# A change to a kernel

A Trainium2 kernel in Tile for eight cores. Each change is traced through the code before it is run; then its result is given, and at the end why.

## The inputs

From the reference program:

~~~python
D_MODEL = 2048
BATCH = 1
SEQ = 1024
DEPTH = 1
D_MIX = D_MODEL
POOL_WIDTH = D_MIX // 2
SSM_WIDTH = D_MIX - POOL_WIDTH
POOL_WINDOWS = (2, 4, 8, 16)
N_POOL_GROUPS = len(POOL_WINDOWS)
POOL_GROUP = POOL_WIDTH // N_POOL_GROUPS
SSM_GROUP = 16
N_SSM_GROUPS = SSM_WIDTH // SSM_GROUP
SSM_STATE = 64
PLE_DIM = 256
EPS = 1e-6
DT_MIN = 1e-3
DT_MAX = 1e-1
A_RE_MAX = -1e-4
kernel_name = "hybrid_pool_s5_parallel_heads"
_drawn_inputs = setup_float32
def setup_float32(seed: int = 0) -> dict:
    key = jax.random.key(0)
    ks = jax.random.split(key, 20)
    f32 = jnp.float32
    n = lambda k, shape, s: jax.random.normal(k, shape, f32) * s
    x = jax.random.normal(ks[0], (BATCH, SEQ, D_MODEL), f32)
    p = jax.random.normal(ks[1], (DEPTH, BATCH, SEQ, PLE_DIM), f32)
    norm_gain = 1.0 + n(ks[2], (DEPTH, D_MODEL), 0.02)
    w_in = n(ks[3], (DEPTH, D_MODEL, 2 * D_MIX), D_MODEL ** -0.5)
    w_pool = n(ks[4], (DEPTH, N_POOL_GROUPS, POOL_GROUP, POOL_GROUP), POOL_GROUP ** -0.5)
    pool_scale = 1.0 + n(ks[5], (DEPTH, POOL_WIDTH), 0.02)
    a_re = -0.5 + n(ks[6], (DEPTH, N_SSM_GROUPS, SSM_STATE), 0.01)
    a_im = (math.pi * jnp.arange(SSM_STATE, dtype=f32))[None, None, :] + n(
        ks[7], (DEPTH, N_SSM_GROUPS, SSM_STATE), 0.01)
    log_dt = jax.random.uniform(ks[8], (DEPTH, N_SSM_GROUPS), f32,
                                math.log(DT_MIN), math.log(DT_MAX))
    b_scale = (2.0 * SSM_GROUP) ** -0.5
    b_re = n(ks[9], (DEPTH, N_SSM_GROUPS, SSM_STATE, SSM_GROUP), b_scale)
    b_im = n(ks[10], (DEPTH, N_SSM_GROUPS, SSM_STATE, SSM_GROUP), b_scale)
    c_scale = SSM_STATE ** -0.5
    c_re = n(ks[11], (DEPTH, N_SSM_GROUPS, SSM_GROUP, SSM_STATE), c_scale)
    c_im = n(ks[12], (DEPTH, N_SSM_GROUPS, SSM_GROUP, SSM_STATE), c_scale)
    d_skip = n(ks[13], (DEPTH, SSM_WIDTH), 1.0)
    w_glu = n(ks[14], (DEPTH, SSM_WIDTH, 2 * SSM_WIDTH), SSM_WIDTH ** -0.5)
    w_out = n(ks[15], (DEPTH, D_MIX, D_MODEL), D_MIX ** -0.5)
    w_ple = n(ks[16], (DEPTH, PLE_DIM, D_MODEL), PLE_DIM ** -0.5)
    w_ple_gate = n(ks[17], (DEPTH, D_MODEL, D_MODEL), D_MODEL ** -0.5)
    final_gain = 1.0 + n(ks[18], (D_MODEL,), 0.02)
    return {"x": x, "p": p, "norm_gain": norm_gain, "w_in": w_in, "w_pool": w_pool,
            "pool_scale": pool_scale, "a_re": a_re, "a_im": a_im, "log_dt": log_dt,
            "b_re": b_re, "b_im": b_im, "c_re": c_re, "c_im": c_im, "d_skip": d_skip,
            "w_glu": w_glu, "w_out": w_out, "w_ple": w_ple, "w_ple_gate": w_ple_gate,
            "final_gain": final_gain}
def setup_float32(seed=0):
    import zlib
    import numpy as np
    out = dict(_drawn_inputs(seed))
    spreads = {}
    factors = {'norm_gain': 5.666,
     'pool_scale': 22.026,
     'a_re': 64.0,
     'a_im': 41.92,
     'log_dt': 42.184,
     'b_re': 58.896,
     'b_im': 58.88,
     'c_re': 59.28,
     'c_im': 58.264,
     'final_gain': 8.054,
     'p': 7.946,
     'w_ple': 7.938,
     'w_ple_gate': 8.0}
    for name, (base, spread) in spreads.items():
        noise = np.random.default_rng([zlib.crc32(name.encode()), seed]).standard_normal(out[name].shape)
        drawn = base * np.exp(spread * noise) if base else spread * noise
        out[name] = __import__('jax').numpy.asarray(drawn.astype(out[name].dtype))
    for name, factor in factors.items():
        out[name] = (out[name] * factor).astype(out[name].dtype)
    return out
def setup_inputs():
    return {k: jnp.asarray(v).astype(jnp.bfloat16) for k, v in setup_float32(0).items()}
~~~

## The kernel

This version passes the check below.

~~~python
import math
import numpy as np
from concourse import mybir, bass
from concourse.masks import make_identity
from concourse.libnrt import CoreAddress, get_dma_mask_from_physical, logical_to_physical_core_id
BF = mybir.dt.bfloat16
F32 = mybir.dt.float32
ACT = mybir.ActivationFunctionType
OP = mybir.AluOpType
RG = [list(range(8))]
ALL8 = ("core_a", "core_b", "hbm")
P = 128
MAGIC = 12582912.0
TWO_PI = 2.0 * math.pi
def input_shard_spec():
    return {
        "x": (None, ALL8, None),
        "p": (None, None, ALL8, None),
        "w_pool": (None, ("core_a", "core_b"), None, "hbm"),
        "pool_scale": (None, ALL8),
        "a_re": (None, ALL8, None),
        "a_im": (None, ALL8, None),
        "log_dt": (None, ALL8),
        "b_re": (None, ALL8, None, None),
        "b_im": (None, ALL8, None, None),
        "c_re": (None, ALL8, None, None),
        "c_im": (None, ALL8, None, None),
        "d_skip": (None, ALL8),
        "w_out": (None, None, ALL8),
        "w_ple": (None, None, ALL8),
        "w_ple_gate": (None, None, ALL8),
        "final_gain": (ALL8,),
    }
KEEP = {"w_ssm", "w_pf", "w_sg", "w_pg", "w_gl", "w_o", "w_pe", "w_g", "E1", "E2", "WV", "WS", "TB", "cosR", "sinR", "dec",
        "fg", "tab", "psc_raw", "ident", "mhalf", "F1", "Rk", "dk", "id16", "w_p2", "wpl", "wpT"}
def _core_table():
    t = np.zeros((8, 32), np.float32)
    for r in range(8):
        w = 2 << (r // 2)
        t[r, 0] = 1.0 / w
        for i in range(16):
            t[r, 1 + i] = w / min(i + 1, w)
    return t
def _split(v):
    c1 = np.float32(np.frombuffer(np.uint32(np.float32(v).view(np.uint32) & 0xFFFF0000).tobytes(), np.float32)[0])
    r = v - float(c1)
    c2 = np.float32(np.frombuffer(np.uint32(np.float32(r).view(np.uint32) & 0xFFFF0000).tobytes(), np.float32)[0])
    c3 = np.float32(r - float(c2))
    return float(c1), float(c2), float(c3)
def kernel(tc, ins, outs):
    nc = tc.nc
    out = outs[0]
    V, S, G, T, D = nc.vector, nc.scalar, nc.gpsimd, nc.tensor, nc.sync
    from contextlib import ExitStack
    with ExitStack() as es, ExitStack() as es2:
        pool = es.enter_context(tc.tile_pool(name="sb", bufs=1))
        ps = es.enter_context(tc.tile_pool(name="ps", bufs=1, space=bass.MemoryType.PSUM))
        cur = [pool]
        def sb(shape, dt, name, **kw):
            return (cur[0] if name not in KEEP else pool).tile(shape, dt, name=name, **kw)
        def acc(name):
            return ps.tile([P, 1024], F32, name=name, tag="acc", bufs=2)
        def sm(name, shape=None, dt=F32):
            return ps.tile(shape or [P, 512], dt, name=name, tag="sm", bufs=4)
        hn = [sb([P, 8, 512], BF, f"hn{q}") for q in range(4)]
        pT = sb([P, 2, 8, 128], BF, "pT")
        xc = sb([P, 8, 256], BF, "xc")
        gall = [sb([P, 8, 8, 128], BF, "gall")]
        yaall = [sb([P, 8, 512], BF, f"yaall{h}") for h in range(2)]
        yball = [sb([P, 8, 512], BF, f"yball{h}") for h in range(2)]
        hall = hn
        fin = [yaall[0], yball[0], yaall[1], yball[1]]
        fsm = [sb([P, 8, 2], F32, f"fsm{q}") for q in range(4)]
        shared = [*hn, pT, xc, *gall, *yaall, *yball, *fsm]
        early = ExitStack()
        cur[0] = early.enter_context(tc.tile_pool(name="early", bufs=1))
        es2.enter_context(tc.manual_schedule())
        SYNC = mybir.DependencyInfo(mybir.DependencyClass.Sync, mybir.DependencyReason.DATA)
        x_sb = sb([P, 2048], BF, "x_sb")
        for i in range(2):
            D.dma_start(out=x_sb[:, i * 1024:(i + 1) * 1024], in_=ins["x"][0, :, i * 1024:(i + 1) * 1024])
        one = sb([P, 1], F32, "one")
        V.memset(one[:], 1.0)
        dummy = sb([P, 1], F32, "dummy")
        S.activation(dummy[:], one[:], ACT.Exp)
        pidS = D.partition_id()
        w_in = ins["w_in"]
        def wslice(pid, blk, n, g=False, lo=0, nk=16):
            off = (pid >> 1) * 256 if g else pid * 128 + blk * 1024
            return w_in[0, lo * P:(lo + nk) * P, bass.ds(off, n)].rearrange("(k p) c -> p k c", p=P)
        ldt = sb([P, 8], BF, "ldt")
        S.dma_start(out=ldt[:], in_=ins["log_dt"][0, :].partition_broadcast(P))
        a_raw = sb([8, 2, 2, 64], BF, "a_raw")
        for i, nm in enumerate(("a_re", "a_im")):
            S.dma_start(out=a_raw[:, i, :, :], in_=ins[nm][0, :, :].unsqueeze(1).to_broadcast([8, 2, 64]))
        gn_raw = sb([16, 128], BF, "gn_raw")
        S.dma_start(out=gn_raw[:], in_=ins["norm_gain"][0, :].rearrange("(k p) -> k p", p=P))
        ident = sb([P, P], BF, "ident")
        make_identity(nc, ident[:])
        mhalf = sb([P, 1], F32, "mhalf")
        G.memset(mhalf[:], -0.5)
        c_raw = sb([P, 2, 2, 64], BF, "c_raw")
        b_raw = sb([P, 2, 8, 16], BF, "b_raw")
        for i, nm in enumerate(("c_re", "c_im")):
            G.dma_start(out=c_raw[:, i, :, :], in_=ins[nm][0, :, :, :].rearrange("g c n -> (g c) n").unsqueeze(1).to_broadcast([P, 2, 64]))
        for i, nm in enumerate(("b_re", "b_im")):
            for h in range(2):
                G.dma_start(out=b_raw[h * 64:(h + 1) * 64, i, :, :], in_=ins[nm][0, :, :, :].rearrange("g n c -> n g c"))
        w_ssm = sb([P, 16, 128], BF, "w_ssm", tag="wB")
        D.dma_start(out=w_ssm[:], in_=wslice(pidS, 2, 128))
        w_sg = sb([P, 16, 128], BF, "w_sg")
        D.dma_start(out=w_sg[:, 0:8], in_=wslice(pidS, 3, 128, lo=0, nk=8))
        dsk = sb([16, 8], BF, "dsk")
        D.dma_start(out=dsk[:], in_=ins["d_skip"][0, :].rearrange("(g c) -> c g", c=16))
        id16 = sb([16, 16], F32, "id16")
        TB = sb([P, 8, 128], BF, "TB")
        with tc.collective(replica_groups=RG, shared_outs=[t[:] for t in shared], sems=21) as cc:
            sems = list(cc.sems)
            def bcast(dst, src, sem, pat="R p f -> S p R f", a2a=False, wait=True, **kw):
                k = {"rearrange": pat} if a2a else {"repeat": pat}
                return cc.remote_dma_broadcast_einops(dst, src, remote_sem=sem, **k, **kw)
            ss = sb([P, 2], F32, "ss")
            junk = sb([P, 1024], BF, "junk", tag="ta")
            junk2 = sb([P, 1024], BF, "junk2", tag="tb")
            dt = sb([P, 8], F32, "dt")
            S.activation(dt[:], ldt[:], ACT.Exp)
            S.activation(junk[:], x_sb[:, 0:1024], ACT.Square, accum_out=ss[:, 0:1])
            aps = sm("aps", [P, 2, 8], BF)
            for i in range(2):
                T.transpose(aps[:, i, :], a_raw[:, i, :, :].rearrange("g h n -> g (h n)"), ident[:8, :8])
            lam_re = sb([P, 8], F32, "lam_re")
            lam_im = sb([P, 8], F32, "lam_im")
            V.tensor_scalar(lam_re[:], aps[:, 0, :], -1e-4, None, OP.min)
            V.tensor_copy(lam_im[:], aps[:, 1, :])
            Ad = sb([P, 8], F32, "Ad")
            ang = sb([P, 8], F32, "ang")
            V.tensor_mul(Ad[:], lam_re[:], dt[:])
            V.tensor_mul(ang[:], lam_im[:], dt[:])
            V.scalar_tensor_tensor(junk2[:], x_sb[:, 1024:2048], 1.0, x_sb[:, 1024:2048], OP.mult, OP.mult, accum_out=ss[:, 1:2])
            ms = sb([P, 1], F32, "ms")
            V.tensor_scalar(ms[:], ss[:, 0:1], ss[:, 1:2], None, OP.add)
            V.tensor_scalar(ms[:], ms[:], 1.0 / 2048, 1e-6, OP.mult, OP.add)
            rstd = sb([P, 1], F32, "rstd")
            G.tensor_tensor(rstd[:], ms[:], mhalf[:], OP.pow)
            tau = sb([P, 4, 8, 9], F32, "tau")
            G.iota(tau[:], [[0, 4], [0, 8], [1, 9]], base=0, channel_multiplier=0, allow_small_or_imprecise_dtypes=True)
            kio = sb([P, 8, 128], F32, "kio", tag="tc")
            G.iota(kio[:], [[0, 8], [1, 128]], base=0, channel_multiplier=0, allow_small_or_imprecise_dtypes=True)
            nrd = sb([P, 8], F32, "nrd")
            red = sb([P, 8], F32, "red")
            frac = sb([P, 8], F32, "frac")
            f8 = sb([P, 8], F32, "f8")
            n8 = sb([P, 8], F32, "n8")
            c1, c2, c3 = _split(TWO_PI)
            V.tensor_scalar(nrd[:], ang[:], 1.0 / TWO_PI, MAGIC, OP.mult, OP.add)
            V.tensor_scalar(nrd[:], nrd[:], MAGIC, None, OP.subtract)
            V.scalar_tensor_tensor(red[:], nrd[:], -c1, ang[:], OP.mult, OP.add)
            xn = sb([P, 2048], BF, "xn")
            gain = sb([P, 16], F32, "gain")
            gps = sm("gps", [P, 16], BF)
            T.transpose(gps[:], gn_raw[:], ident[:16, :16])
            xt = []
            for q in range(4):
                V.tensor_scalar(xn[:, q * 512:(q + 1) * 512], x_sb[:, q * 512:(q + 1) * 512], rstd[:, 0:1], None, OP.mult)
                if q == 0:
                    V.tensor_copy(gain[:], gps[:])
                tp = sm(f"xt{q}", [P, 4, 128], BF)
                for i in range(4):
                    kt = q * 4 + i
                    T.transpose(tp[:, i, :], xn[:, kt * 128:(kt + 1) * 128], ident[:])
                xt.append(tp)
            ht = [sb([P, 512], BF, f"ht{q}") for q in range(4)]
            def evac(q):
                if q % 2 == 0:
                    return V.tensor_mul(ht[q][:].rearrange("p (i t) -> p i t", i=4), xt[q][:], gain[:, q * 4:q * 4 + 4].unsqueeze(2).to_broadcast([P, 4, 128]))
                for i in range(4):
                    r = S.activation(ht[q][:, i * 128:(i + 1) * 128], xt[q][:, i, :], ACT.Copy, scale=gain[:, q * 4 + i:q * 4 + i + 1])
                return r
            def send(q):
                inc = bcast(hn[q][:], ht[q][:], sems[q])
                cc.wait_inc(sems[q], inc, acquire=[hn[q][:]])
            evac(0)
            ev1 = evac(1)
            V.scalar_tensor_tensor(red[:], nrd[:], -c2, red[:], OP.mult, OP.add)
            V.scalar_tensor_tensor(red[:], nrd[:], -c3, red[:], OP.mult, OP.add)
            V.tensor_scalar(frac[:], red[:], 1.0 / TWO_PI, None, OP.mult)
            send(0)
            mg_in = sb([P, 8, 9], F32, "mg_in")
            V.tensor_mul(mg_in[:], tau[:, 0, :, :], Ad[:].unsqueeze(2).to_broadcast([P, 8, 9]))
            V.tensor_scalar(f8[:], frac[:], 8.0, None, OP.mult)
            V.tensor_scalar(n8[:], f8[:], MAGIC, MAGIC, OP.add, OP.subtract)
            V.tensor_sub(f8[:], f8[:], n8[:])
            mag = sb([P, 8, 9], F32, "mag")
            S.activation(mag[:], mg_in[:], ACT.Exp)
            S.activation(dummy[:], mag[:, 0, 0:1], ACT.Silu)
            send(1)
            evac(2)
            send(2)
            ev3 = evac(3)
            G.tensor_mul(kio[:], kio[:], f8[:].unsqueeze(2).to_broadcast([P, 8, 128]))
            send(3)
            inc = bcast(xc[:], x_sb[:], sems[5], "R p (S c) -> S p R c", a2a=True)
            cc.wait_inc(sems[5], inc, acquire=[xc[:]])
            kr = sb([P, 8, 128], F32, "kr", tag="td")
            G.tensor_scalar(kr[:], kio[:], MAGIC, MAGIC, OP.add, OP.subtract)
            G.tensor_sub(kio[:], kio[:], kr[:])
            cps = sm("cps", [P, 2, 128], BF)
            for i in range(2):
                T.transpose(cps[:, i, :], c_raw[:, i].rearrange("p h n -> p (h n)"), ident[:])
            cT = sb([P, 2, 8, 16], F32, "cT")
            ld = D.dma_start(out=w_sg[:, 8:16], in_=wslice(pidS, 3, 128, lo=8, nk=8))
            tc.add_manual_dep(ld.ins, ev3.ins.name, SYNC)
            w_p2 = sb([P, 16, 256], BF, "w_p2", tag="wA")
            ld = D.dma_start(out=w_p2[:], in_=wslice(pidS, 0, 256, True))
            tc.add_manual_dep(ld.ins, ev3.ins.name, SYNC)
            wpl = sb([P, 2, 128], BF, "wpl")
            D.dma_start(out=wpl[:], in_=ins["w_pool"][0, 0, :, :].rearrange("(k p) c -> p k c", p=P))
            p_sb = sb([P, 256], BF, "p_sb")
            D.dma_start(out=p_sb[:], in_=ins["p"][0, 0, :, :])
            psc_raw = sb([P, 1], BF, "psc_raw")
            D.dma_start(out=psc_raw[:], in_=ins["pool_scale"][0, :].rearrange("(p o) -> p o", o=1))
            fg = sb([P, 256], BF, "fg")
            D.dma_start(out=fg[:], in_=ins["final_gain"][:].partition_broadcast(P))
            w_pg = sb([P, 16, 128], BF, "w_pg")
            D.dma_start(out=w_pg[:], in_=wslice(pidS, 1, 128))
            def proj(dst, w, q):
                for h in range(2):
                    for i in range(4):
                        kt = q * 4 + i
                        T.matmul(dst[:, h * 512:(h + 1) * 512], lhsT=w[:, kt, :],
                                 rhs=hn[q][:, 4 * h:4 * h + 4, i * 128:(i + 1) * 128],
                                 start=(kt == 0), stop=(kt == 15))
            a_s = acc("a_s")
            a_g = acc("a_g")
            ph = sb([P, 4], F32, "ph")
            for i, (lo, hi) in enumerate(((0.25, 0.5), (0.5, 0.75), (0.25, 0.0), (0.5, 0.25))):
                V.memset(ph[0:64, i:i + 1], lo)
                V.memset(ph[64:128, i:i + 1], hi)
            th1 = sb([P, 2, 8], F32, "th1")
            th2 = sb([P, 2, 8], F32, "th2")
            V.tensor_scalar(th1[:, 0], frac[:], 0.25, None, OP.add)
            V.tensor_copy(th1[:, 1], frac[:])
            V.tensor_scalar(th2[:], th1[:], MAGIC, MAGIC, OP.add, OP.subtract)
            V.tensor_sub(th1[:], th1[:], th2[:])
            sc = sb([P, 2, 8], F32, "sc")
            S.activation(sc[:], th1[:], ACT.Sin, scale=6.283185)
            tt = sb([P, 4, 8, 9], F32, "tt")
            t2 = sb([P, 4, 8, 9], F32, "t2")
            V.tensor_mul(tt[:], tau[:], frac[:].unsqueeze(1).unsqueeze(3).to_broadcast([P, 4, 8, 9]))
            V.tensor_add(tt[:], tt[:], ph[:].unsqueeze(2).unsqueeze(3).to_broadcast([P, 4, 8, 9]))
            V.tensor_scalar(t2[:], tt[:], MAGIC, MAGIC, OP.add, OP.subtract)
            V.tensor_sub(tt[:], tt[:], t2[:])
            cs4 = sb([P, 4, 8, 9], F32, "cs4")
            S.activation(cs4[:], tt[:], ACT.Sin, scale=6.283185)
            nre = sb([P, 8], F32, "nre")
            nim = sb([P, 8], F32, "nim")
            den = sb([P, 8], F32, "den")
            tq = sb([P, 8], F32, "tq")
            tr = sb([P, 8], F32, "tr")
            qre = sb([P, 8], F32, "qre")
            qim = sb([P, 8], F32, "qim")
            V.tensor_mul(den[:], lam_re[:], lam_re[:])
            V.tensor_mul(tq[:], lam_im[:], lam_im[:])
            V.tensor_mul(nre[:], sc[:, 0], mag[:, :, 1])
            V.tensor_mul(nim[:], sc[:, 1], mag[:, :, 1])
            V.tensor_add(den[:], den[:], tq[:])
            V.tensor_scalar(nre[:], nre[:], 1.0, None, OP.subtract)
            V.reciprocal(den[:], den[:])
            V.tensor_mul(qre[:], nre[:], lam_re[:])
            V.tensor_mul(tq[:], nim[:], lam_im[:])
            V.tensor_mul(qim[:], nim[:], lam_re[:])
            V.tensor_mul(tr[:], nre[:], lam_im[:])
            V.tensor_add(qre[:], qre[:], tq[:])
            V.tensor_sub(qim[:], qim[:], tr[:])
            V.tensor_mul(qre[:], qre[:], den[:])
            V.tensor_mul(qim[:], qim[:], den[:])
            V.tensor_mul(cs4[:], cs4[:], mag[:].unsqueeze(1).to_broadcast([P, 4, 8, 9]))
            Y1 = sb([P, 8, 8], F32, "Y1")
            Y2 = sb([P, 8, 8], F32, "Y2")
            ty = sb([P, 8, 8], F32, "ty")
            tz = sb([P, 8, 8], F32, "tz")
            qreb = qre[:].unsqueeze(2).to_broadcast([P, 8, 8])
            qimb = qim[:].unsqueeze(2).to_broadcast([P, 8, 8])
            V.tensor_mul(Y1[:], cs4[:, 2, :, 0:8], qreb)
            V.tensor_mul(ty[:], cs4[:, 3, :, 0:8], qimb)
            V.tensor_mul(Y2[:], cs4[:, 3, :, 0:8], qreb)
            V.tensor_mul(tz[:], cs4[:, 2, :, 0:8], qimb)
            V.tensor_add(Y1[:], Y1[:], ty[:])
            V.tensor_sub(Y2[:], Y2[:], tz[:])
            F1 = sb([P, 8, 8, 16], BF, "F1")
            f1a = sb([P, 8, 8, 16], F32, "f1a", tag="ta")
            f1b = sb([P, 8, 8, 16], F32, "f1b", tag="tb")
            for j in range(8):
                V.tensor_mul(f1a[:, :, j, :], b_raw[:, 0], Y1[:, :, 7 - j:8 - j].to_broadcast([P, 8, 16]))
                (V if j < 3 else G).tensor_mul(f1b[:, :, j, :], b_raw[:, 1], Y2[:, :, 7 - j:8 - j].to_broadcast([P, 8, 16]))
            V.tensor_copy(cT[:].rearrange("p i g c -> p i (g c)"), cps[:])
            V.tensor_add(F1[:], f1a[:], f1b[:])
            S.activation(one[:], one[:], ACT.Copy)
            sinR = sb([P, 1024], BF, "sinR")
            cosR = sb([P, 1024], BF, "cosR")
            S.activation(sinR[:], kio[:].rearrange("p g k -> p (g k)"), ACT.Sin, scale=6.283185)
            hpi = sb([P, 1], F32, "hpi")
            V.memset(hpi[:], math.pi / 2)
            S.activation(kr[:], kio[:], ACT.Abs)
            S.activation(cosR[:], kr[:].rearrange("p g k -> p (g k)"), ACT.Sin, scale=-6.283185, bias=hpi[:])
            dec = sb([P, 8, 128], F32, "dec")
            V.tensor_copy(dec[:], mag[:, :, 8:9].to_broadcast([P, 8, 128]))
            V.memset(dec[:, :, 0:1], 0.0)
            warm = sm("warm")
            for i in range(7):
                T.matmul(warm[:], lhsT=ident[:], rhs=xn[:, 0:512], start=True, stop=True)
            proj(a_s, w_ssm, 0)
            proj(a_g, w_sg, 0)
            proj(a_s, w_ssm, 1)
            proj(a_s, w_ssm, 2)
            proj(a_s, w_ssm, 3)
            proj(a_g, w_sg, 1)
            WV = sb([P, 8, 128], BF, "WV")
            WS = sb([P, 8, 128], BF, "WS")
            wvp = sm("wvp", [P, 8, 128], BF)
            for g in range(8):
                T.transpose(wvp[:, g, :], F1[:, g].rearrange("p j c -> p (j c)"), ident[:])
            S.activation(WV[:], wvp[:], ACT.Copy)
            S.activation(WS[:, :, 0:64], wvp[:, :, 64:128], ACT.Copy)
            S.activation(WS[:, :, 64:128], wvp[:, :, 0:64], ACT.Copy, scale=-1.0)
            E1 = sb([P, 8, 9, 16], BF, "E1")
            E2 = sb([P, 8, 9, 16], BF, "E2")
            e1 = sb([P, 8, 9, 16], F32, "e1", tag="ta")
            e2 = sb([P, 8, 9, 16], F32, "e2", tag="tb")
            cre = cT[:, 0].unsqueeze(2).to_broadcast([P, 8, 9, 16])
            cim = cT[:, 1].unsqueeze(2).to_broadcast([P, 8, 9, 16])
            X1 = cs4[:, 0].unsqueeze(3).to_broadcast([P, 8, 9, 16])
            X2 = cs4[:, 1].unsqueeze(3).to_broadcast([P, 8, 9, 16])
            V.tensor_mul(e1[:], cre, X1)
            G.tensor_mul(e2[:], cim, X2)
            e3 = sb([P, 8, 9, 16], F32, "e3", tag="te")
            e4 = sb([P, 8, 9, 16], F32, "e4", tag="tf")
            G.tensor_mul(e4[:], cim, X1)
            V.tensor_add(E1[:], e1[:], e2[:])
            V.tensor_mul(e3[:], cre, X2)
            make_identity(nc, id16[:])
            dkf = sb([16, 8], F32, "dkf")
            dk = sb([16, 8, 16], F32, "dk")
            G.tensor_copy(dkf[:], dsk[:])
            G.tensor_mul(dk[:], id16[:].unsqueeze(1).to_broadcast([16, 8, 16]), dkf[:].unsqueeze(2).to_broadcast([16, 8, 16]))
            V.tensor_sub(E2[:], e3[:], e4[:])
            G.memset(TB[:], 0.0)
            pp = sm("pp", [P, 2, 128], BF)
            for i in range(2):
                T.transpose(pp[:, i, :], p_sb[:, i * 128:(i + 1) * 128], ident[:])
            pt_s = sb([P, 256], BF, "pt_s")
            S.copy(pt_s[:], pp[:].rearrange("p a b -> p (a b)"))
            inc = bcast(pT[:], pt_s[:].rearrange("p (a t) -> p a t", a=2), sems[4], "R p a t -> S p a R t")
            cc.wait_inc(sems[4], inc, acquire=[pT[:]])
            pidG = G.partition_id()
            tab_d = nc.inline_tensor(_core_table(), name="core_tab")
            tab = sb([P, 32], F32, "tab")
            G.dma_start(out=tab[:], in_=tab_d[bass.ds(pidG, 1), :].squeeze(0).partition_broadcast(P))
            early.close()
            cur[0] = es2.enter_context(tc.tile_pool(name="late", bufs=1, reuse_waits="tile"))
            us = sb([P, 1024], BF, "us", tag="zb")
            S.copy(us[:, 0:512], a_s[:, 0:512])
            V.tensor_copy(us[:, 512:1024], a_s[:, 512:1024])
            proj(a_g, w_sg, 2)
            tk = sm("tk", [P, 8, 128], BF)
            ut = sb([P, 8, 8, 16], BF, "ut", tag="zc")
            for j in range(8):
                T.transpose(tk[:, j, :], us[:, bass.ds(j, 128, 8)], ident[:])
            V.tensor_copy(ut[:].rearrange("p g j c -> p j g c"), tk[:].rearrange("p j (g c) -> p j g c", g=8))
            xT = [sb([P, 1024], BF, f"xT{ct}") for ct in range(2)]
            for ct in range(2):
                xp = sm("xp", [P, 8, 128], BF)
                for R in range(8):
                    T.transpose(xp[:, R, :], xc[:, R, ct * 128:(ct + 1) * 128], ident[:])
                S.copy(xT[ct][:].rearrange("p (j k) -> p k j", j=8), xp[:].rearrange("p r (k j) -> p (r k) j", j=8))
            up = sm("up", [P, 8, 128], BF)
            for g in range(8):
                T.transpose(up[:, g, :], ut[:, g].rearrange("p j c -> p (j c)"), ident[:])
            U = sb([P, 8, 128], BF, "U")
            V.tensor_copy(U[:], up[:])
            zb = sb([P, 1024], BF, "zb", tag="zb")
            zc = sb([P, 8, 128], BF, "zc", tag="zc")
            zs = sb([P, 8, 128], BF, "zs")
            m1 = sb([P, 1024], F32, "m1", tag="m1")
            m2 = sb([P, 1040], F32, "m2", tag="m2")
            for h in range(2):
                vp = sm("vp")
                vs = sm("vs")
                for g4 in range(4):
                    g = h * 4 + g4
                    T.matmul(vp[:, g4 * 128:(g4 + 1) * 128], lhsT=WV[:, g, :], rhs=U[:, g, :], start=True, stop=True)
                    T.matmul(vs[:, g4 * 128:(g4 + 1) * 128], lhsT=WS[:, g, :], rhs=U[:, g, :], start=True, stop=True)
                sl = slice(h * 512, (h + 1) * 512)
                V.tensor_mul(m1[:, sl], vp[:], cosR[:, sl])
                V.tensor_mul(m2[:, sl], vs[:], sinR[:, sl])
                V.tensor_add(m1[:, sl], m1[:, sl], m2[:, sl])
                V.tensor_tensor_scan(zb[:, sl], dec[:, 4 * h:4 * h + 4, :].rearrange("p g k -> p (g k)"), m1[:, sl], 0.0, OP.mult, OP.add)
                V.tensor_mul(zc[:, 4 * h:4 * h + 4].rearrange("p g k -> p (g k)"), zb[:, sl], cosR[:, sl])
                (G if h == 0 else V).tensor_mul(zs[:, 4 * h:4 * h + 4].rearrange("p g k -> p (g k)"), zb[:, sl], sinR[:, sl])
            wpT = sb([P, 2, 2048], BF, "wpT", tag="wC")
            for kq in range(4):
                fp = sm("fp", [P, 2, 512], BF)
                for i in range(4):
                    for c in range(2):
                        kt = kq * 4 + i
                        T.transpose(fp[:, c, i * 128:(i + 1) * 128], w_p2[:, kt, c * 128:(c + 1) * 128], ident[:])
                S.copy(wpT[:, :, kq * 512:(kq + 1) * 512], fp[:])
            proj(a_g, w_sg, 3)
            Rk = sb([16, 8, 128], BF, "Rk")
            for hf in range(2):
                kp = sm("kp", [16, 4, 128])
                for g4 in range(4):
                    g = hf * 4 + g4
                    T.matmul(kp[:, g4, :], lhsT=F1[:, g, 7, :], rhs=E1[:, g, 0:8, :].rearrange("p t c -> p (t c)"), start=True, stop=True)
                gs = slice(hf * 4, hf * 4 + 4)
                V.tensor_add(Rk[:, gs, 0:16], kp[:, :, 0:16], dk[:, gs, :])
                S.copy(Rk[:, gs, 16:128], kp[:, :, 16:128])
            for j in range(8):
                D.dma_start(out=TB[j * 16:(j + 1) * 16, :, j * 16:128], in_=Rk[:, :, 0:(8 - j) * 16])
            sgs = sb([P, 1024], BF, "sgs")
            for h in range(2):
                S.activation(sgs[:].rearrange("p (j k) -> p k j", j=8)[:, 64 * h:64 * h + 64, :],
                             a_g[:, h * 512:(h + 1) * 512].rearrange("p (k j) -> p k j", j=8), ACT.Silu)
            cs = sb([P, 16 + 1024], F32, "cs", tag="m2")
            ones = sb([P, 1024], BF, "ones")
            G.memset(ones[:], 1.0)
            G.memset(cs[:, 0:16], 0.0)
            w_pf = sb([P, 16, 128], BF, "w_pf")
            for kq in range(4):
                fp2 = sm("fp2", [P, 4, 128])
                for i in range(4):
                    kt = kq * 4 + i
                    for c in range(2):
                        T.matmul(fp2[:, i, :], lhsT=wpT[:, c, kt * 128:(kt + 1) * 128], rhs=wpl[:, c, :], start=(c == 0), stop=(c == 1))
                S.copy(w_pf[:, kq * 4:(kq + 1) * 4, :], fp2[:])
            w_gl = sb([P, 8, 2, 128], BF, "w_gl", tag="wB")
            for i in range(2):
                D.dma_start(out=w_gl[:, :, i, :], in_=ins["w_glu"][0, :, bass.ds(pidS * 128 + i * 1024, 128)].rearrange("(k p) c -> p k c", p=P))
            w_pe = sb([P, 2, 256], BF, "w_pe")
            D.dma_start(out=w_pe[:], in_=ins["w_ple"][0, :, :].rearrange("(k p) c -> p k c", p=P))
            w_o = sb([P, 16, 256], BF, "w_o", tag="wC")
            D.dma_start(out=w_o[:], in_=ins["w_out"][0, :, :].rearrange("(k p) c -> p k c", p=P))
            w_g = sb([P, 16, 256], BF, "w_g", tag="wA")
            D.dma_start(out=w_g[:], in_=ins["w_ple_gate"][0, :, :].rearrange("(k p) c -> p k c", p=P))
            a_p = acc("a_p")
            for q in range(4):
                proj(a_p, w_pf, q)
            tot = []
            def ssm_out(h):
                yp = sm("yp")
                for g4 in range(4):
                    g = h * 4 + g4
                    b0 = g4 * 128
                    T.matmul(yp[:, b0:b0 + 128], lhsT=TB[:, g, :], rhs=U[:, g, :], start=True, stop=False)
                    T.matmul(yp[:, b0 + 1:b0 + 128], lhsT=E1[:, g, 1:9, :].rearrange("p t c -> p (t c)"), rhs=zc[:, g, 0:127], start=False, stop=False)
                    T.matmul(yp[:, b0 + 1:b0 + 128], lhsT=E2[:, g, 1:9, :].rearrange("p t c -> p (t c)"), rhs=zs[:, g, 0:127], start=False, stop=True)
                for g4 in range(4):
                    g = h * 4 + g4
                    gl = sb([P, 128], BF, f"gl{g}")
                    S.activation(gl[:], yp[:, g4 * 128:g4 * 128 + 128], ACT.Gelu_apprx_tanh)
                    tot.append(bcast(gall[0][g * 16:(g + 1) * 16], gl[:].rearrange_multi_partition("(j c) k -> j c k", c=16), sems[6], "R j c k -> S c j R k"))
            ssm_out(0)
            ssm_out(1)
            cc.wait_inc(sems[6], sum(tot), acquire=[t[:] for t in gall])
            psc = sb([P, 1], F32, "psc")
            V.tensor_copy(psc[:], psc_raw[:])
            V.tensor_tensor_scan(cs[:, 16:], ones[:], a_p[:], 0.0, OP.mult, OP.add)
            pidV = V.partition_id()
            win = sb([P, 1024], F32, "win", tag="m1")
            V.tensor_sub(win[:], cs[:, 16:], cs[:, bass.ds(nc.s_assert_within(16 - (1 << ((pidV >> 1) + 1)), 0, 14), 1024)])
            V.tensor_mul(win[:, 0:16], win[:, 0:16], tab[:, 1:17])
            V.scalar_tensor_tensor(win[:], win[:], tab[:, 0:1], a_p[:], OP.mult, OP.subtract)
            a_q = acc("a_q")
            for q in range(4):
                proj(a_q, w_pg, q)
            pgs = sb([P, 1024], BF, "pgs")
            for h in range(2):
                S.activation(pgs[:, h * 512:(h + 1) * 512], a_q[:, h * 512:(h + 1) * 512], ACT.Silu)
            ya = sb([P, 1024], BF, "ya")
            V.scalar_tensor_tensor(ya[:].rearrange("p (j k) -> p k j", j=8), win[:].rearrange("p (k j) -> p k j", j=8), psc[:, 0:1],
                                   pgs[:].rearrange("p (k j) -> p k j", j=8), OP.mult, OP.mult)
            inc = sum(bcast(yaall[h][:], ya[:, h * 512:(h + 1) * 512], sems[7]) for h in range(2))
            cc.wait_inc(sems[7], inc, acquire=[t[:] for t in yaall])
            ple = sb([P, 8, 256], BF, "ple")
            for b in range(0, 8, 2):
                pp_ = sm("plep", [P, 2, 256])
                for i in range(2):
                    for k2 in range(2):
                        T.matmul(pp_[:, i, :], lhsT=pT[:, k2].rearrange("p r t -> p (r t)")[:, bass.ds(b + i, 128, 8)], rhs=w_pe[:, k2, :], start=(k2 == 0), stop=(k2 == 1))
                S.activation(ple[:, b:b + 2, :], pp_[:], ACT.Copy, scale=0.5)
            th = sb([P, 1024], F32, "th", tag="m1")
            tg = sb([P, 1040], F32, "tg", tag="m2")
            for h in range(2):
                ag = acc(f"ag{h}")
                for ct in (1, 0):
                    for R in range(8):
                        T.matmul(ag[:, ct * 512:ct * 512 + 512], lhsT=w_gl[:, R, ct, :], rhs=gall[0][:, 4 * h:4 * h + 4, R, :],
                                 start=(R == 0), stop=(R == 7))
                sl = slice(h * 512, (h + 1) * 512)
                S.activation(th[:, sl], ag[:, 512:1024], ACT.Tanh, scale=0.5)
                V.scalar_tensor_tensor(tg[:, sl], th[:, sl], 1.0, ag[:, 0:512], OP.add, OP.mult)
                yb = sb([P, 512], BF, f"yb{h}")
                V.scalar_tensor_tensor(yb[:], tg[:, sl], 0.5, sgs[:, sl], OP.mult, OP.mult)
                inc = bcast(yball[h][:], yb[:], sems[8 + h])
                cc.wait_inc(sems[8 + h], inc, acquire=[yball[h][:]])
            hnat = sb([P, 8, 256], BF, "hnat")
            for h in range(2):
                hT = sb([P, 2, 512], BF, f"hT{h}")
                for ct in range(2):
                    o_ = sm(f"ao{h}{ct}")[:]
                    for R in range(8):
                        T.matmul(o_, lhsT=w_o[:, R, ct * 128:(ct + 1) * 128], rhs=yaall[h][:, R, :], start=(R == 0), stop=False)
                    for R in range(8):
                        T.matmul(o_, lhsT=w_o[:, 8 + R, ct * 128:(ct + 1) * 128], rhs=yball[h][:, R, :], start=False, stop=(R == 7))
                    V.tensor_add(hT[:, ct, :], o_, xT[ct][:, h * 512:(h + 1) * 512])
                inc = sum(bcast(hall[2 * h + ct][:], hT[:, ct, :], sems[10 + h]) for ct in range(2))
                cc.wait_inc(sems[10 + h], inc, acquire=[hall[2 * h + ct][:] for ct in range(2)])
                hp = sm("hp", [P, 4, 256], BF)
                for b in range(4):
                    for ct in range(2):
                        T.transpose(hp[:, b, ct * 128:(ct + 1) * 128], hT[:, ct, b * 128:(b + 1) * 128], ident[:])
                V.tensor_copy(hnat[:, 4 * h:4 * h + 4, :], hp[:])
            def gate(q):
                fs = sb([P, 2, 256], BF, f"fs{q}")
                sqs = sb([P, 2], F32, f"sqs{q}")
                for i in range(2):
                    b = q * 2 + i
                    gp = sm("gp", [P, 256])
                    for R in range(8):
                        for ct in range(2):
                            T.matmul(gp[:], lhsT=hall[2 * (b // 4) + ct][:, R, (b % 4) * 128:(b % 4 + 1) * 128], rhs=w_g[:, R * 2 + ct, :],
                                     start=(R == 0 and ct == 0), stop=(R == 7 and ct == 1))
                    t_ = cur[0].tile([P, 256], F32, name="t_", bufs=2)
                    S.activation(t_[:], gp[:], ACT.Tanh, scale=0.5)
                    V.scalar_tensor_tensor(t_[:], t_[:], 1.0, ple[:, b, :], OP.add, OP.mult)
                    V.tensor_add(t_[:], t_[:], hnat[:, b, :])
                    j_ = cur[0].tile([P, 256], BF, name="j_", bufs=2)
                    S.activation(j_[:], t_[:], ACT.Square, accum_out=sqs[:, i:i + 1])
                    V.tensor_mul(fs[:, i, 0:256], t_[:], fg[:])
                for arm in tc.SwitchCoreId([mybir.EngineType.Pool], n=128):
                    rank = arm.logical % 8
                    root = logical_to_physical_core_id(arm.logical - rank, 0)
                    to = CoreAddress.from_physical(root)
                    masks = [get_dma_mask_from_physical(logical_to_physical_core_id(arm.logical - rank + r, 0), root) for r in range(8)]
                    cc.remote_dma(fin[q][:, rank, :], fs[:].rearrange("p a b -> p (a b)"), remote_sem=sems[12 + q],
                                  pid=to.pnc, routing_id=to.rid, dma_engine_mask=masks[rank])
                    if rank == 0:
                        cc.wait_inc(sems[12 + q], sum(bin(m).count("1") for m in masks), acquire=[fin[q][:]])
                inc2 = bcast(fsm[q][:], sqs[:], sems[16 + q])
                cc.wait_inc(sems[16 + q], inc2, acquire=[fsm[q][:]])
            def finish(q):
                fv = fin[q][:].rearrange("p r (b c) -> p r b c", b=2)
                for i in range(2):
                    b = q * 2 + i
                    st = cur[0].tile([P, 1], F32, name="st", bufs=2)
                    V.reduce_sum(st[:], fsm[q][:, :, i], axis=mybir.AxisListType.X)
                    V.tensor_scalar(st[:], st[:], 1.0 / 2048, 1e-6, OP.mult, OP.add)
                    G.tensor_tensor(st[:], st[:], mhalf[:], OP.pow)
                    ob = cur[0].tile([P, 8, 256], BF, name="ob", bufs=2)
                    V.tensor_scalar(ob[:], fv[:, :, i, :], st[:, 0:1], None, OP.mult)
                    D.dma_start(out=out[0, bass.ds(b, 128, 8), :], in_=ob[:].rearrange("p r c -> p (r c)"))
            for q in range(4):
                gate(q)
                if q:
                    finish(q - 1)
            finish(3)
~~~

## The check

Each version is built for the chip and then run in the instruction-level simulator with its race detector on. The run must end, and the outputs must be finite and agree with the reference within bounds. A version can fail by a data race, a semaphore race, a deadlock, NaN or inf, wrong values, a read of memory that it has not written, or a refusal by the build. The simulator fills memory that was never written with NaN and refuses most reads of bytes that still belong to an earlier tile. Tile gives a tile its slot at its first write; tiles of one tag take their slots in the order in which the code first writes them, while other ready work may be reordered; a deadlock over slots is found when the kernel is built.

## Change 1, to the kernel above

~~~diff
--- before.py
+++ after.py
@@ -542,22 +542,23 @@
                     root = logical_to_physical_core_id(arm.logical - rank, 0)
                     to = CoreAddress.from_physical(root)
                     masks = [get_dma_mask_from_physical(logical_to_physical_core_id(arm.logical - rank + r, 0), root) for r in range(8)]
-                    cc.remote_dma(fin[q][:, rank, :], fs[:].rearrange("p a b -> p (a b)"), remote_sem=sems[12 + q],
-                                  pid=to.pnc, routing_id=to.rid, dma_engine_mask=masks[rank])
+                    for dst, src in ((fin[q][:, rank, :], fs[:].rearrange("p a b -> p (a b)")), (fsm[q][:, rank, :], sqs[:])):
+                        cc.remote_dma(dst, src, remote_sem=sems[12 + q], pid=to.pnc, routing_id=to.rid, dma_engine_mask=masks[rank])
                     if rank == 0:
-                        cc.wait_inc(sems[12 + q], sum(bin(m).count("1") for m in masks), acquire=[fin[q][:]])
-                inc2 = bcast(fsm[q][:], sqs[:], sems[16 + q])
-                cc.wait_inc(sems[16 + q], inc2, acquire=[fsm[q][:]])
+                        cc.wait_inc(sems[12 + q], 2 * sum(bin(m).count("1") for m in masks), acquire=[fin[q][:], fsm[q][:]])
             def finish(q):
                 fv = fin[q][:].rearrange("p r (b c) -> p r b c", b=2)
+                st = sb([P, 2], F32, f"st{q}")
+                V.reduce_sum(st[:], fsm[q][:].rearrange("p r i -> p i r"), axis=mybir.AxisListType.X)
+                V.tensor_scalar(st[:], st[:], 1.0 / 2048, 1e-6, OP.mult, OP.add)
+                G.tensor_tensor(st[:], st[:], mhalf[:].to_broadcast([P, 2]), OP.pow)
                 for i in range(2):
                     b = q * 2 + i
-                    st = cur[0].tile([P, 1], F32, name="st", bufs=2)
-                    V.reduce_sum(st[:], fsm[q][:, :, i], axis=mybir.AxisListType.X)
-                    V.tensor_scalar(st[:], st[:], 1.0 / 2048, 1e-6, OP.mult, OP.add)
-                    G.tensor_tensor(st[:], st[:], mhalf[:], OP.pow)
                     ob = cur[0].tile([P, 8, 256], BF, name="ob", bufs=2)
-                    V.tensor_scalar(ob[:], fv[:, :, i, :], st[:, 0:1], None, OP.mult)
+                    if i == 0:
+                        V.tensor_scalar(ob[:], fv[:, :, i, :], st[:, i:i + 1], None, OP.mult)
+                    else:
+                        S.activation(ob[:], fv[:, :, i, :], ACT.Copy, scale=st[:, i:i + 1])
                     D.dma_start(out=out[0, bass.ds(b, 128, 8), :], in_=ob[:].rearrange("p r c -> p (r c)"))
             for q in range(4):
                 gate(q)
~~~

### Trace

1. Hunks in order.
 - Gate loop: the single `cc.remote_dma` of `fs` becomes two, adding `sqs` [128,2] F32 into `fsm[q][:, rank, :]`. Both use `sems[12 + q]`.
 - Root wait: the target doubles, and `acquire` gains `fsm[q][:]`.
 - Removed: the `bcast` of `sqs` and the wait on `sems[16 + q]`.
 - `finish`: one `st{q}` [128,2] replaces four small operations per block. `reduce_sum` now reads a permuted `fsm[q]`, and the pow uses `mhalf` broadcast to [128,2].
 - Output scale: i=0 stays on VectorE, i=1 moves to ScalarE as `ACT.Copy`. No PSUM bank or pool tag of the early phases is touched.

2. Semaphore arithmetic. Each rank r sends two transfers, both with `dma_engine_mask=masks[rank]`, to the core `root`. The code's own counting gives popcount(masks[r]) per transfer. Over eight ranks and two transfers, that is 2 * sum(popcount). The wait is `2 * sum(bin(m).count("1") for m in masks)`, the exact total. The Trainium skill's DMA page warns that two DMAs sharing a semaphore can let a partial count pass before an earlier one has landed. Could root pass early here? The target is the complete count of all sixteen transfers, so no missing increment can be made up by another. Each q has its own semaphore: 12, 13, 14, 15. Indices 16 to 19 fall idle, and `sems=21` still allocates them. The count matches.

3. Shapes of the new transfer. `fsm[q]` is [128,8,2] F32, and `fsm[q][:, rank, :]` is [128,2]. For rank 0 the slice starts at byte 0 of the row, for rank 3 at byte 24, for rank 7 at byte 56, each 8 bytes long. `sqs[:]` is also [128,2] F32, with column i filled by `accum_out=sqs[:, i:i + 1]` for i=0 and i=1. Both columns are written before the switch in program order, and Tile tracks the source dependency. Destinations are disjoint per rank, and partitions stay on dim 0. The sizes agree.

4. Does removing the broadcast remove an ordering that protected `fin`? `fin` is `[yaall[0], yball[0], yaall[1], yball[1]]`.
 - Root reads the h=0 pair in the w_o matmuls. A sender reaches its q=0 transfer only after `gate(0)` consumes `hall[0]` and `hall[1]`, which include root's slices. Root sends `hall[1]` after its ct=1 result, so the h=0 reads are finished. That also covers q=1.
 - For q=2 and q=3, `hall[2]` and `hall[3]` carry the same evidence for the h=1 pair.

 The lost `sems[16 + q]` wait was not what closed this. The new write into root's `fsm[q]` has no earlier reader at all, since each `fsm[q]` is a separate tile used once.

5. Who writes `fsm[q]`, core by core? Before the change, `inc2 = bcast(fsm[q][:], sqs[:], sems[16 + q])` used the default pattern `"R p f -> S p R f"`, and the wait followed outside the arms. Every core received all eight slices and acquired them.

 After it, the destination core is `to = CoreAddress.from_physical(root)`, with `root = logical_to_physical_core_id(arm.logical - rank, 0)`. For arm.logical 0, 3 and 7, `arm.logical - rank` is 0 in each case. All eight senders write rank 0's memory. Ranks 1 to 7 receive no `sqs` slice, not even their own.

 Is there another writer on those ranks? `fsm = [sb([P, 8, 2], F32, f"fsm{q}") for q in range(4)]` is allocated without a memset. A search for `fsm` finds only the shared list, this transfer, its wait and `finish`. It sits in the long-lived `sb` pool under its own name with bufs=1, so it does not share a slot with an earlier tile. The bytes are never written on ranks 1 to 7.

6. Does `finish` run on those ranks? The loop `for q in range(4): gate(q)` and `finish(q - 1)` stands outside `tc.SwitchCoreId`, with no rank guard. So `V.reduce_sum(st[:], fsm[q][:].rearrange("p r i -> p i r"), ...)` runs on all eight cores. On rank 1 at q=0, it reads 16 F32 values per partition that hold the fill NaN. The same happens at q=1 and at q=3. The acquire in the `if rank == 0` arm records a write for scheduling but moves no bytes into ranks 1 to 7.

7. Why did `fin` survive the same root-only delivery? On ranks 1 to 7 its aliases `yaall` and `yball` had been filled by earlier all-core broadcasts, so reads there were of stale but written, finite data. `fsm` has no such earlier life. Its only all-core write was the removed broadcast. The analogy that makes the hunk look safe therefore does not hold.

8. Consequences on those ranks. `st` becomes NaN, the multiply and add keep it, pow on GpSimd keeps it, and both `ob` blocks become NaN and go to `out`. Which core's `out` is compared is not in the printed lines. The read itself happens regardless, before any output is written.

9. Remaining operands.
 - `G.tensor_tensor(st[:], st[:], mhalf[:].to_broadcast([P, 2]), OP.pow)` reads SBUF only, and GpSimd is legal there.
 - The permuted reduce has free shape [2,8] with X as innermost 8, giving [128,2], equal to `st`.
 - `S.activation(..., ACT.Copy, scale=st[:, i:i + 1])` is the per-partition pointer form of an ACTIVATE, from SBUF to SBUF, of shape [128,8,256] into bf16.
 - `ob` has bufs=2: q=0 uses slots 0 and 1, then q=1 reuses them after the output DMAs release them, with no cycle.
 - `st{q}` adds 8 bytes of payload in four named tiles, a small growth.

10. Weighing. The counts, shapes, engines and slot reuse close. The unwritten `fsm[q]` on ranks 1 to 7 does not, and it is certain on every schedule from the first `finish(0)`. The expected failure is a read of never-written memory, appearing as NaN from the fill; the NaN-result category is the nearest alternative. A pass would need the non-root reads to go unexamined.

Verdict before the run: it reads memory that it has not written, or goes out of bounds (chance of passing: 17 in 100).

### Result

The version read memory that it had not written, or went out of bounds.

~~~text
concourse.bass_interp.WorkerFailure: Worker process crashed during simulation: 2 (exit code 1), 3 (exit code 1), 4 (exit code 1), 5 (exit code 1), 6 (exit code 1), 7 (exit code 1), 8 (exit code 1)
Worker 2 raised RuntimeError: Attempt to read data for sbuf tensor fsm0_111 (id: 17) accessed memory that's uninitialized
(The other workers' errors are in this exception's `raised`, and on stderr.)
~~~

## Why change 1 failed

Another version passed the same check. Against the failing version:

~~~diff
--- before.py
+++ after.py
@@ -70,11 +70,13 @@
         yball = [sb([P, 8, 512], BF, f"yball{h}") for h in range(2)]
         hall = hn
         fin = [yaall[0], yball[0], yaall[1], yball[1]]
-        fsm = [sb([P, 8, 2], F32, f"fsm{q}") for q in range(4)]
-        shared = [*hn, pT, xc, *gall, *yaall, *yball, *fsm]
+        fsa = sb([P, 4, 8, 2], F32, "fsa")
+        fsm = [fsa[:, q] for q in range(4)]
+        shared = [*hn, pT, xc, *gall, *yaall, *yball, fsa]
         early = ExitStack()
         cur[0] = early.enter_context(tc.tile_pool(name="early", bufs=1))
         es2.enter_context(tc.manual_schedule())
+        V.memset(fsa[:], 1.0)
         SYNC = mybir.DependencyInfo(mybir.DependencyClass.Sync, mybir.DependencyReason.DATA)
         x_sb = sb([P, 2048], BF, "x_sb")
         for i in range(2):
@@ -545,11 +547,11 @@
                     for dst, src in ((fin[q][:, rank, :], fs[:].rearrange("p a b -> p (a b)")), (fsm[q][:, rank, :], sqs[:])):
                         cc.remote_dma(dst, src, remote_sem=sems[12 + q], pid=to.pnc, routing_id=to.rid, dma_engine_mask=masks[rank])
                     if rank == 0:
-                        cc.wait_inc(sems[12 + q], 2 * sum(bin(m).count("1") for m in masks), acquire=[fin[q][:], fsm[q][:]])
+                        cc.wait_inc(sems[12 + q], 2 * sum(bin(m).count("1") for m in masks), acquire=[fin[q][:], fsm[q]])
             def finish(q):
                 fv = fin[q][:].rearrange("p r (b c) -> p r b c", b=2)
                 st = sb([P, 2], F32, f"st{q}")
-                V.reduce_sum(st[:], fsm[q][:].rearrange("p r i -> p i r"), axis=mybir.AxisListType.X)
+                V.reduce_sum(st[:], fsm[q].rearrange("p r i -> p i r"), axis=mybir.AxisListType.X)
                 V.tensor_scalar(st[:], st[:], 1.0 / 2048, 1e-6, OP.mult, OP.add)
                 G.tensor_tensor(st[:], st[:], mhalf[:].to_broadcast([P, 2]), OP.pow)
                 for i in range(2):
~~~

The message lists workers 2 to 8 as crashed and, for worker 2, names `fsm0_111` as uninitialized; the other workers' errors are not printed. Worker 1 is absent and is likely rank 0.

In the passing kernel `bcast(fsm[q][:], sqs[:], sems[16 + q])` pushed every rank's sums to all eight cores. The change sends them by `cc.remote_dma` with `pid=to.pnc`, where `to` comes from `root`, built from `arm.logical - rank`: rank 0 for every sender. No other line writes `fsm` on the seven other cores.

`finish(0)` has no rank guard, so there `V.reduce_sum(st[:], fsm[q][:]...)` reads bytes that nothing wrote. Declaring the count with `acquire` moves no data. The rule is the check's refusal of unwritten reads. `fin` went only to the root before too, but its aliases `yaall` and `yball` had been filled everywhere by broadcasts.

The repair makes one `fsa` and runs `V.memset(fsa[:], 1.0)` on every core. On the root all eight slices are overwritten. Elsewhere the sum is 8 and the scale finite, so the read is legal but its value meaningless: the check is silenced there, not supplied with the real sums.

On a chip (not run) likely only the checker objects: the root gets every slice, and the others' output was already built from stale `fin` in the version that passed.

The trace in hindsight. The forecast was right. Step 5 decided it, by following `root` to rank 0 for all senders and finding no second writer; step 6 put the unguarded `finish` on ranks 1 to 7, and the seven crashed workers agree. Step 1 has a false count: "four small operations per block" were three instructions, `V.reduce_sum`, `V.tensor_scalar` and `G.tensor_tensor`, beside a tile allocation. The recounted offsets 0, 24 and 56, the doubled wait total and the `hall` argument of step 4 hold. The NaN chain of step 8 and the "appearing as NaN from the fill" of step 10 did not come about: the simulator refused the read itself, so no NaN reached `st` or `out`. Step 8 left open which core's `out` is compared; the crash does not settle it, though the root-only `fin` of the passing kernel suggests the root's.

To carry over. When an all-core broadcast becomes a send to one root, check that every core which still runs the reader has some earlier write of that buffer, or that the reader is guarded by rank.
